# A change to a kernel

A Trainium2 kernel in raw Bass. Each change is traced through the code before it is run; then its result is given, and at the end why.

## The inputs

From the reference program:

~~~python
D_MODEL = 1024
BATCH = 1
SEQ = 512
DEPTH = 2
DEC_BATCH = 8
DEC_SEQ = 8
PAST_LEN = 256
PAGE_SIZE = 128
EPS = 1e-6
DN_HEADS = 4
DN_HEAD_DIM = 128
DN_WIDTH = DN_HEADS * DN_HEAD_DIM
CONV_WIDTH = 4
DN_CHUNK = 64
SWA_GROUPS = ((128, 1), (512, 4), (2048, 16))
N_SWA_GROUPS = len(SWA_GROUPS)
SWA_HEADS = 4
SWA_HEAD_DIM = 64
SWA_WIDTH = N_SWA_GROUPS * SWA_HEADS * SWA_HEAD_DIM
SWA_OUT = SWA_HEADS * SWA_HEAD_DIM
SWA_BLOCK = 128
ROPE_THETA = 10000.0
POOL_WINDOWS = (2, 4, 8, 16)
N_POOL_GROUPS = len(POOL_WINDOWS)
POOL_GROUP = 384
POOL_WIDTH = N_POOL_GROUPS * POOL_GROUP
POOL_BUF = max(POOL_WINDOWS) - 1
N_BRANCH = 3
IN_SIZES = (3 * DN_WIDTH, DN_WIDTH, DN_HEADS, DN_HEADS, 3 * SWA_WIDTH, POOL_WIDTH, N_BRANCH * D_MODEL)
IN_COLS = sum(IN_SIZES)
PEER_KEYS = 128
PEER_EXPERTS = PEER_KEYS * PEER_KEYS
PEER_HEADS = 8
PEER_TOPK = 16
PEER_DKEY = 256
PEER_BLOCK = 128
kernel_name = "hybrid_deltanet_dilated_pool_peer_step"
~~~

The reference program's inputs, by name, type and shape:

~~~text
x_prompt: float32 [1, 512, 1024]
x_sample: float32 [8, 8, 1024]
state_delta: float32 [2, 8, 4, 128, 128]
state_conv: float32 [2, 8, 3, 1536]
cache_win0: float32 [2, 8, 128, 2, 4, 64]
cache_win1: float32 [2, 8, 256, 2, 4, 64]
cache_win2: float32 [2, 8, 256, 2, 4, 64]
state_pool: float32 [2, 8, 15, 1536]
norm_mix: float32 [2, 1024]
w_in: float32 [2, 1024, 8968]
conv_w: float32 [2, 4, 1536]
a_log: float32 [2, 4]
dt_bias: float32 [2, 4]
dn_norm: float32 [2, 128]
w_pool: float32 [2, 4, 384, 384]
pool_scale: float32 [2, 1536]
w_branch: float32 [2, 2304, 1024]
w_out: float32 [2, 1024, 1024]
norm_ffn: float32 [2, 1024]
peer_query: float32 [2, 1024, 2048]
peer_subkeys: float32 [2, 2, 128, 128]
peer_up: float32 [2, 16384, 1024]
peer_down: float32 [2, 16384, 1024]
norm_final: float32 [1024]
~~~

## The kernel

This version passes the check below. Parts that the changes do not touch are left out, as marked.

~~~python
import math
import numpy as np
from contextlib import ExitStack
import concourse.bass as bass
from concourse import mybir
F32 = mybir.dt.float32
U32 = mybir.dt.uint32
ALU = mybir.AluOpType
ACT = mybir.ActivationFunctionType
AX = mybir.AxisListType
D = 1024
DEPTH = 2
SEQ, NB, NT = 512, 8, 8
PAST = 256
EPS = 1e-6
H, HD = 4, 128
QKV = 3 * H * HD
CONV = 4
GROUPS = ((128, 1), (512, 4), (2048, 16))
SLOTS, SD = 4, 64
SW = len(GROUPS) * SLOTS * SD
POOLS = (2, 4, 8, 16)
PG = 384
PW = len(POOLS) * PG
PBUF = max(POOLS) - 1
# ... lines 26 to 32 left out
P = 128
TILES = 5
KT = D // P
NS = NB * NT
TOK = SEQ + NS
HALF = TOK // 2
ROWS = [P, P, P, P, NS]
# ... lines 40 to 44 left out
def cols(n):
    return slice(n * P, n * P + ROWS[n])
_at = 0
CONST = {}
# ... lines 49 to 55 stand in the diff
NEG = -1.0e30
def constants():
    c = np.zeros((P, N_CONST), np.float32)
    def put(name, a):
        o, n = CONST[name]
        c[: a.shape[0], o:o + n] = a.reshape(a.shape[0], -1)
# ... lines 62 to 74 left out
    for _, dil in GROUPS[1:]:
# ... lines 76 to 80 left out
    for _, dil in GROUPS[1:]:
        seg.append((PAST + t - np.arange(PAST)[None]) % dil == 0)
    k = np.arange(32)[None]
    for _, dil in GROUPS:
# ... lines 85 to 88 left out
    ang = pos.astype(np.float32).reshape(TILES, P).T[:, :, None] * inv.astype(np.float32)
    put("cos", np.cos(ang))
    put("sin", np.sin(ang))
    cnt = [1.0 / np.minimum(float(w), np.arange(16) + 1.0) for w in POOLS]
# ... lines 93 to 114 stand in the diff
        self.pe_d = make("pe_d")
        self.pe_e = make("pe_e")
        self.act_a = make("act_a")
        self.act_b = make("act_b")
# ... lines 119 to 123 left out
        self.dve_c = make("dve_c")
# ... lines 125 to 178 stand in the diff
        self.delta_stored = keep("delta_stored")
        self.keys_stored = keep("keys_stored")
        self.merge_in = [keep(f"merge_in{i}") for i in range(MERGE_RING)]
        self.gate_weights = [keep(f"gate_weights{i}") for i in range(GATE_RING)]
# ... lines 183 to 188 left out
AT_MIX, AT_LATE, AT_WORK = 0, 8192, 16384
AT_OC = AT_WORK + 16384
class Room:
    def __init__(self, nc, at, end):
        self.nc, self.at, self.end = nc, at, end
    def __call__(self, name, shape, dt=F32):
        at = self.at
# ... lines 196 to 200 left out
class Link:
    def __init__(self, eng, sem):
        self.eng, self.sem, self.n, self.base = eng, sem, 0, 0
# ... lines 204 to 207 left out
def bc(ap, dim, n):
    v = ap.unsqueeze(dim)
    shape = list(v.shape)
    shape[dim] = n
    return v.broadcast_to(shape)
def table(g, name, rows=P):
    o, n = CONST[name]
    return g.consts[0:rows, o:o + n]
def ident(g, rows=P):
    return table(g, "ident", rows)[:, 0:rows]
def layer(ap, l):
# ... lines 219 to 230 stand in the diff
    if True:
        with nc.Block() as block:
            @block.sync
            def _(sp):
                sp.dma_start(gam[:], gamma.broadcast_to([P, D])).then_inc(s.loaded, 16)
                for to, src in sources:
# ... lines 237 to 242 stand in the diff
                act.wait_ge(s.filled, 1)
# ... lines 244 to 252 left out
                if transposed:
                    for u in range(2 * TILES):
                        n, half = u // 2, u % 2
# ... lines 256 to 272 left out
            if transposed:
                @block.tensor
                def _(pe):
                    for u in range(2 * TILES):
                        n, half = u // 2, u % 2
                        pe.wait_ge(s.dve_b, n + 1)
                        if u >= 4:
                            pe.wait_ge(s.act_c, u - 3)
                        for k in range(4):
                            kk = 4 * half + k
# ... lines 283 to 289 stand in the diff
        pe.wait_ge(free_a, u - BANKS_A + 1)
# ... lines 291 to 294 left out
        last = nc.tensor.matmul(part_b(g, u), weights(k), rhs(k)[:, HALF:TOK], start=k == 0, stop=k == nk - 1)
    last.then_inc(done, 1)
# ... lines 297 to 304 left out
def load_slabs(sp, g, ring, sources, ahead=0):
    slab = (g.s.slab0, g.s.slab1)
    for i, src in enumerate(sources):
# ... lines 308 to 313 left out
def slab_ready(eng, g, i, ahead=0):
# ... lines 315 to 322 left out
def delta_stage(nc, g, t, o, l, slab):
    w_in = layer(t["w_in"], l)
    sb = g.space(AT_LATE)
    zT, cc = sb("zT", [P, 4, TOK]), sb("cc", [P, 12, TOK])
# ... lines 327 to 331 left out
    first = inner.above()
# ... lines 333 to 339 stand in the diff
    s = g.s
    wab = sb("wab", [P, KT, 8])
    ext, tail = sb("ext", [P, 12, EXT]), sb("tail", [P, 12, 27])
    vrows, old, new = sb("vrows", [61, P]), sb("old", [24, QKV]), sb("new", [27, QKV])
# ... lines 344 to 346 left out
    with nc.Block() as block:
        @block.sync
        def _(sp):
            load_slabs(sp, g, ring, slabs, ahead=2)
            sp.wait_ge(s.act_d, 1)
            sp.dma_start(layer(o["conv_p"], l).rearrange("b j c -> (b j) c"), new[0:3]).then_inc(s.stored, 16)
            sp.dma_start(layer(o["conv_s"], l).rearrange("b j c -> (b j) c"), new[3:27]).then_inc(s.stored, 16)
            sp.wait_ge(s.stored, 32)
            sp.wait_ge(s.loaded3, 32)
        @block.tensor
        def _(pe):
            for u in range(16):
# ... lines 359 to 380 left out
                if 0 <= c < NORMED:
# ... lines 382 to 387 left out
                    nc.tensor.matmul(g.ps[:, 5, 0:NS], ones[:], sq[:, c % 4, SEQ:TOK], start=True, stop=True).then_inc(s.pe_e, 1)
                if u == 13:
                    pe.wait_ge(s.dve_b, 1)
                    pe.wait_ge(s.dve_d, NORMED)
                    pe.wait_ge(s.ab_read, 1)
                    for c in range(12):
                        last = nc.tensor.transpose(g.ps[0:27, 5 + c // 4, (c % 4) * P:(c % 4 + 1) * P], tail[:, c, :], ident(g))
# ... lines 395 to 400 stand in the diff
        def _(act):
            act.dma_start(vrows[0:48], layer(t["conv_w"], l).rearrange("w (c p) -> (w c) p", p=P)).then_inc(s.loaded, 16)
            act.dma_start(vrows[48:60], layer(t["pool_scale"].rearrange("l (c p) -> l c p", p=P), l)).then_inc(s.loaded, 16)
            act.dma_start(vrows[60:61], t["dn_norm"][bass.ds(l, 1)]).then_inc(s.loaded, 16)
            act.dma_start(old[:], layer(t["state_conv"], l).rearrange("b j c -> (b j) c")).then_inc(s.loaded, 16)
            act.dma_start(wab[:], rows_of(w_in)[:, :, C_AB:C_AB + 8]).then_inc(s.loaded2, 16)
            act.dma_start(heads[:, 0:4], t["a_log"][bass.ds(l, 1)].broadcast_to([P, 4])).then_inc(s.loaded3, 16)
# ... lines 408 to 490 left out
def heads_of(a, n):
    r = ROWS[n]
    return a[0:r, n * 512:n * 512 + H * r].rearrange("p (h c) -> p h c", h=H)
SQ = 4 * 512 + H * NS
DELTA_STORES = 16 * 5
def delta_chunks(nc, g, t, o, l, zT, cc, vecs, ab, heads, gb, sb, slab):
    s = g.s
    krow, vrow = sb("krow", [P, TILES, 512]), sb("vrow", [P, TILES, 512])
    dec, low, lowm, inv, invT, mid = (sb(n, [P, SQ]) for n in ("dec", "low", "lowm", "inv", "invT", "mid"))
    kbg = sb("kbg", [P, TILES, 512])
    st = sb("st", [P, H, NB, HD])
# ... lines 502 to 508 left out
    row = lambda a, n: a[0:ROWS[n], n, :].rearrange("p (h d) -> p h d", h=H)
    bank = lambda b, r, w: g.ps[0:r, b, 0:H * w].rearrange("p (h c) -> p h c", h=H)
# ... lines 511 to 514 left out
    made = lambda unit: units.index(unit) + 1
# ... lines 516 to 519 left out
    turn = lambda unit: units.index(unit) % 2 if units.index(unit) >= wide else 0
# ... lines 521 to 527 left out
    with nc.Block() as block:
# ... lines 529 to 639 left out
        def _(dve):
# ... lines 641 to 691 left out
            for k, step in enumerate(steps):
# ... lines 693 to 695 left out
                for n, j in step:
# ... lines 697 to 702 stand in the diff
                keep = min(GROUPS[i][0], PAST + NT)
                drop = src.shape[1] + NT - keep
                pool.dma_start(dst[:, 0:keep - NT], src[:, drop:]).then_inc(s.stored2, 16)
# ... lines 706 to 713 left out
            for k, step in enumerate(steps):
                for n, j in step:
# ... lines 716 to 720 left out
                    else:
                        pool.wait_ge(s.pe_a, mixed((n, j - 1)))
                    nc.gpsimd.tensor_tensor(heads_of(lowm, n), heads_of(low, n), bc(level(n, j), 1, H), ALU.mult).then_inc(s.masked, 1)
                    if j == 0:
                        pool.wait_ge(s.masked, made((n, 0)))
                        nc.gpsimd.tensor_tensor(heads_of(invT, n), bc(ident(g, ROWS[n]), 1, H), heads_of(lowm, n), ALU.subtract
# ... lines 727 to 739 stand in the diff
    mean = cl[:].rearrange("p n c -> p (n c)")[:, 0:16].rearrange("p (n h) -> p n h", n=4)
    sd_out = layer(o["delta_s"], l)
    z_of = lambda n: zT[:, :, cols(n)]
    out_bank = lambda n: (3, 1)[n % 2]
    with nc.Block() as block:
        @block.sync
        def _(sp):
            for h in range(H):
                sp.dma_start(st[:, h], layer(t["state_delta"], l)[:, h].rearrange("b d e -> d b e")).then_inc(s.loaded, 16)
            sp.dma_start(slab[:], window_slab(t, l, 0)).then_inc(s.win_slab, 16)
            sp.wait_ge(s.dve_b, 4)
            sp.dma_start(layer(o["delta_p"], l)[0].rearrange("h d e -> d h e"), state[:, 0]).then_inc(s.delta_stored, 16)
            for h in range(H):
                sp.wait_ge(s.dve_c, 2 * h + 2)
                sp.dma_start(sd_out[:, h].rearrange("b d e -> d b e"), st[:, h]).then_inc(s.delta_stored, 16)
        @block.tensor
        def _(pe):
# ... lines 757 to 786 left out
            def turns(n):
# ... lines 788 to 791 left out
                    pe.wait_ge(s.act_a, 5)
# ... lines 793 to 822 stand in the diff
                pe.wait_ge(s.dve_d, 3)
# ... lines 824 to 836 stand in the diff
                    if n >= 2:
                        pe.wait_ge(s.u_copied, n - 1)
                    for h in range(H):
                        last = nc.tensor.matmul(g.ps[:, 6 + n % 2, h * P:(h + 1) * P], heads_of(invT, n)[:, h], row(vrow, n)[:, h],
                                                start=True, stop=True)
                    last.then_inc(s.u_sum, 1)
# ... lines 843 to 852 left out
            sample_carried()
# ... lines 854 to 859 stand in the diff
            turns(1)
# ... lines 861 to 869 left out
            for u in range(2, 2 * H):
# ... lines 871 to 890 stand in the diff
            def turned_w(n):
                act.wait_ge(s.summed, n + 1)
                r = ROWS[n]
                nc.scalar.mul(wT[:, n * 512:n * 512 + H * r], g.ps[:, n % 2, 0:H * r], -1.0).then_inc(s.act_a, 1)
# ... lines 895 to 905 left out
                turned_w(n)
# ... lines 907 to 920 stand in the diff
            act.wait_ge(s.dve_e, 1)
            nc.scalar.activation(rn, rn, ACT.Sqrt).then_inc(s.act_d, 1)
        @block.vector
        def _(dve):
            link = Link(dve, s.link_dve)
            def new_values(n):
                dve.wait_ge(s.x_sum, n)
# ... lines 928 to 996 left out
            for u in range(2, 2 * H):
                sample_state(u)
                if u == 3:
                    dve.wait_ge(s.act_d, 1)
                    dve.wait_ge(s.link_dve, link.base + link.n)
# ... lines 1002 to 1008 stand in the diff
class Gates:
    def __init__(self, nc, g, t, l, sb):
        self.nc, self.g, self.l = nc, g, l
        self.w = rows_of(layer(t["w_in"], l))
        self.rows = layer(t["gate_rows"], l)
        self.ring, self.out = sb("gate_ring", [P, GATE_RING, KT, P]), sb("gate_out", [P, GATE_OUT, TOK])
# ... lines 1015 to 1023 left out
    def project(self, pe, v, bank=7, behind=0):
        nc, g, s = self.nc, self.g, self.g.s
        i, at = v // 2, v % 2 * HALF
# ... lines 1027 to 1034 left out
    def copy(self, act, v, bank=7):
        g, s = self.g, self.g.s
        i, at = v // 2, v % 2 * HALF
        if v % 2 == 0 and (self.l or i >= GATE_OUT):
            act.wait_ge(s.gate_stored[i % GATE_OUT], 16 * (self.l * (GATE_UNITS // GATE_OUT) + i // GATE_OUT))
        act.wait_ge(s.gate_sum, self.l * 2 * GATE_UNITS + v + 1)
# ... lines 1041 to 1047 stand in the diff
    late, sb = g.space(AT_LATE), g.space(AT_WORK)
    vals_s, qkT_s = late("vals_s", [P, SW]), late("qkT_s", [P, 12, NS])
    vals = g.space(AT_VALUES)("vals", [P, 4, SW])
    gates = Gates(nc, g, t, l, sb)
# ... lines 1052 to 1066 stand in the diff
    qk = sb("qk", [P, TILES, 2 * SW])
    tmp = sb("tmp", [P, 2, 4 * 24 * 32])
# ... lines 1069 to 1090 stand in the diff
            for i in range(1, 6):
                if i >= 2:
# ... lines 1093 to 1101 stand in the diff
                pool.wait_ge(s.act_b, 3 * TILES + n + 1)
                if n >= 2:
                    pool.wait_ge(s.dve_a, 2 * (n - 1))
                nc.gpsimd.tensor_tensor(work(n, 2), half(n, 1), trig("sin", n), ALU.mult).then_inc(s.pool_a, 1)
                nc.gpsimd.tensor_tensor(work(n, 3), half(n, 1), trig("cos", n), ALU.mult).then_inc(s.pool_a, 1)
# ... lines 1107 to 1146 left out
        def _(act):
            for i in range(6):
                for n in range(TILES):
# ... lines 1150 to 1154 left out
                    else:
                        nc.scalar.copy(dst[:, 0:WB // 2], g.ps[0:NS, u % 4, 0:WB // 2]).then_inc(s.link_act, 1)
                        nc.scalar.copy(dst[:, WB // 2:WB], g.ps[NS:P, u % 4, 0:WB // 2]).then_inc(s.act_b, 1)
                    if i == 5 and n == 0:
                        act.wait_ge(s.delta_stored, DELTA_STORES * (l + 1))
                    for j in range(3 if i == 5 else 0):
                        v = 3 * n + j
# ... lines 1162 to 1169 stand in the diff
            dve.wait_ge(s.delta_stored, DELTA_STORES * (l + 1))
            for n in range(TILES):
                dve.wait_ge(s.act_b, 3 * TILES + n + 1)
                link(nc.vector.tensor_tensor(work(n, 0), half(n, 0), trig("cos", n), ALU.mult))
                link(nc.vector.tensor_tensor(work(n, 1), half(n, 0), trig("sin", n), ALU.mult))
                dve.wait_ge(s.pool_a, 2 * n + 2)
                nc.vector.tensor_tensor(half(n, 0), work(n, 0), work(n, 2), ALU.subtract).then_inc(s.dve_a, 1)
# ... lines 1177 to 1183 stand in the diff
    units = [(n, h) for n in range(4) for h in range(SLOTS)]
    qT = lambda n, i, h: qkT[(h % 2) * SD:(h % 2 + 1) * SD, 2 * i + h // 2, cols(n)]
    kTt = lambda m0, m1, i, h: qkT[(h % 2) * SD:(h % 2 + 1) * SD, 6 + 2 * i + h // 2, m0 * P:m1 * P]
    def segments(n):
        out, at = [], 0
        for i in range(3):
# ... lines 1190 to 1192 left out
            at += w
        return out, at
    mask = table(g, "amask")
# ... lines 1196 to 1205 stand in the diff
        @block.tensor
# ... lines 1207 to 1303 left out
S_CACHED, S_OWN = 5 * P, QUAD * NT
S_WIDTH = S_CACHED + 3 * S_OWN
S_UNITS = [(half, pair) for half in range(2) for pair in range(2)]
# ... lines 1307 to 1310 left out
    def __init__(self, g, t, l, sb):
        self.g, self.t, self.l = g, t, l
        self.keys = sb("kc", [P, KEY_RING, 5, 256])
        self.values = [sb("vc", [P, QUAD, 5, 256]), sb("vc", [P, QUAD, 5, 256])]
# ... lines 1315 to 1327 left out
def window_samples(nc, g, t, l, vals_s, qkT_s, gates, caches, turned, low, high, slots):
# ... lines 1329 to 1338 left out
    key_group = lambda q: kTc[:, 4 * (q % 10):4 * (q % 10) + 4, :]
# ... lines 1340 to 1345 stand in the diff
        def _(sp):
            for b in range(KEY_RING, NB):
                sp.wait_ge(s.pe_a, (10 * (b - KEY_RING) + 9) // 4 + 1)
                caches.load_keys(sp, b, key_rows[b % KEY_RING])
                if b == KEY_RING + 1:
                    caches.load_values(sp, 1, s.loaded2)
            sp.dma_start(pool_slab(slots, 0), pool_weights(t, l, 0)).then_inc(s.pool_slab, 16)
        @block.tensor
        def _(pe):
# ... lines 1355 to 1366 left out
            def scores(u):
                half, pair = S_UNITS[u]
                bank = score_bank(u)
# ... lines 1370 to 1584 left out
def pool_stage(nc, g, t, o, l, oc, slots, merge):
    s = g.s
    sb, high = g.space(AT_WORK), g.space(AT_OC + PW // P * TOK)
# ... lines 1588 to 1591 left out
    new, old = high("new", [PBUF + NS, PW]), high("old", [NB * PBUF, PW])
# ... lines 1593 to 1601 left out
    with nc.Block() as block:
        @block.sync
        def _(sp):
# ... lines 1605 to 1623 left out
            sp.dma_start(pool_p[0], new[0:PBUF]).then_inc(s.stored, 16)
            for b in range(NB):
                sp.dma_start(pool_s[b, PBUF - NT:], new[PBUF + b * NT:PBUF + (b + 1) * NT]).then_inc(s.stored, 16)
# ... lines 1627 to 1632 stand in the diff
                nc.gpsimd.memset(ext[:, i, :, 0:PBUF], 0.0).then_inc(s.filled, 1)
# ... lines 1634 to 1715 left out
            def rows(k):
                gi = group(k)
                act.wait_ge(s.pe_c, k + 1)
                nc.scalar.copy(new[:, gi * PG:(gi + 1) * PG], g.ps[0:PBUF + NS, 7, 0:PG]).then_inc(s.act_c, 1)
# ... lines 1720 to 1738 left out
        def _(dve):
# ... lines 1740 to 1753 left out
            def means(p):
# ... lines 1755 to 1759 left out
                src, other, span = sums[:, p % 2], spare[:, p % 2], 2
                link(nc.vector.tensor_tensor(src[:, 1:UW], e[:, 1:UW], e[:, 0:UW - 1], ALU.add))
                while span < w:
                    link(nc.vector.tensor_tensor(other[:, 2 * span - 1:UW], src[:, 2 * span - 1:UW], src[:, span - 1:UW - span], ALU.add))
                    src, other, span = other, src, 2 * span
# ... lines 1765 to 1776 left out
            for p in range(POOL_UNITS):
                raw(p)
                if p == 0:
                    old_rows(0)
# ... lines 1781 to 1787 stand in the diff
    def __init__(self, g, t, l, slots):
        self.g, self.l, self.slots = g, l, slots
        self.w_b, self.logits = rows_of(layer(t["w_branch"], l)), layer(t["gate_rows"], l)
# ... lines 1791 to 1796 left out
    def load(self, sp, j):
        sem = self.g.s.merge_in[j % MERGE_RING]
# ... lines 1799 to 1803 left out
class Output:
    ORDER = (4, 0, 1, 2, 3)
    def __init__(self, nc, g, t, l, oc, merge, rows, late):
        self.nc, self.g, self.l, self.merge, self.rows, self.late = nc, g, l, merge, rows, late
        self.src = (g.oa, g.ob, oc)
        self.w_o, self.gamma = rows_of(layer(t["w_out"], l)), t["norm_ffn"][bass.ds(l, 1)]
        sb = g.space(AT_WORK)
        self.merged, self.w_out, self.term = sb("merged", [P, KT, TOK]), sb("w_out", [P, KT, D]), sb("term", [P, TOK])
        self.gam, self.junk, self.ss = sb("gam", [P, D]), sb("junk", [P, D]), sb("ss", [P, 8])
        self.columns = [(j, b) for j in range(KT) for b in range(3)]
        self.units = len(self.columns)
# ... lines 1815 to 1818 left out
    def bank(self, n, i):
        return 7 if n == 4 else 4 + 2 * (n % 2) + i
# ... lines 1821 to 1926 left out
    def __init__(self, room):
        self.places = room[:].rearrange("p (i d) -> p i d", i=LATE)
        parts, at = [], 0
        for shape in ((KT, TOK), (3, KT, P), (2, P), (2, P)):
            n = math.prod(shape)
            names = "abc"[:len(shape)]
            sizes = dict(zip(names, shape))
            parts.append(room[:, at:at + n].rearrange(f"p ({' '.join(names)}) -> p {' '.join(names)}", **sizes))
            at += n
        self.hT, self.ring, self.keys, self.keysT = parts
class Router:
    def __init__(self, nc, g, sb, sc, sc0, ids, gates):
        self.nc, self.g, self.sc, self.sc0, self.ids, self.gates = nc, g, sc, sc0, ids, gates
        self.top, self.at = sb("top", [P, 2, TOPK]), sb("at", [P, 2, TOPK], U32)
        self.atf, self.best = sb("atf", [P, 2, TOPK]), sb("best", [P, TOPK])
        self.pos, self.two = sb("pos", [P, TOPK], U32), sb("two", [P, 2, TOPK], U32)
        self.twof, self.num, self.den = sb("twof", [P, 2, TOPK]), sb("num", [P, 2, TOPK]), sb("den", [P, 2, 2])
        self.cand, self.pick = sb("cand", [P, TOPK * TOPK]), sb("pick", [P, 2, TOPK, TOPK])
# ... lines 1945 to 1995 left out
CHOICES = PH * TOPK
# ... lines 1997 to 2016 left out
def score_expert_stage(nc, g, t, l, rows, sc, sc0, ids, gates, router, late, w_q, out, sb):
# ... lines 2018 to 2039 left out
    with nc.Block() as block:
        @block.sync
        def _(sp):
# ... lines 2043 to 2046 left out
            for u in range(NQ):
                if u >= Q_RING:
                    sp.wait_ge(s.pe_a, asked(u - Q_RING))
                sp.dma_start(late.ring[:, u % Q_RING], w_q(u)).then_inc(unit_ring[u % Q_RING], 16)
            sp.wait_ge(s.normed, 1)
            sp.dma_start(rows[NS:P, 4, :], rows[0:NS, 4, :]).then_inc(s.doubled, 16)
            sp.wait_ge(s.gate_ready, len(HEADS))
            sp.wait_ge(s.routed, len(HEADS))
            sp.dma_start(ids[NS:P, 4, 0:CHOICES // 2], ids[0:NS, 4, CHOICES // 2:]).then_inc(s.doubled, 16)
# ... lines 2056 to 2061 stand in the diff
                elif n < TILES - 1 and c0 % TOPK == 0:
                    pool.wait_ge(s.routed, HEADS.index((n, c0 // TOPK)) + 1)
                for k in range(GROUP):
                    q, c = i * GROUP + k, c0 + k
                    if q == EXTENDED:
                        pool.wait_ge(s.pe_b, NQ)
# ... lines 2068 to 2170 left out
        def _(pe):
# ... lines 2172 to 2220 left out
            for i, (n, c0) in enumerate(BY_GROUP):
# ... lines 2222 to 2234 left out
                for k in range(GROUP):
                    q = i * GROUP + k
                    pe.wait_ge(s.diagonal, q + 1)
# ... lines 2238 to 2240 left out
                    ins.then_inc(s.downs_done, 1)
# ... lines 2242 to 2266 stand in the diff
        g.before = sb("before", [P, 1])
        floor, top = nc.sbuf_base, nc.sbuf_top
        floor = -(-floor // 32) * 32
        g.space = lambda at: Room(nc, floor + 4 * at, top)
        g.ps = ctx.enter_context(nc.psum_tensor("ps", [P, 8, 512], F32))
        with nc.Block() as block:
            @block.sync
            def _(sp):
                sp.dma_start(g.consts[:], t["consts"]).then_inc(s.loaded, 16)
                sp.dma_start(g.x[:, 0:4, :], t["x_prompt"][0].rearrange("(n p) d -> p n d", p=P)).then_inc(s.loaded, 16)
                sp.dma_start(g.x[0:NS, 4, :], t["x_sample"].rearrange("b t d -> (b t) d")).then_inc(s.loaded, 16)
                sp.wait_ge(s.loaded, 48)
            @block.gpsimd
            def _(pool):
# ... lines 2281 to 2287 stand in the diff
            g.oa, g.ob = mix("oa", [P, H, TOK]), mix("ob", [P, 2, TOK])
            slab = g.space(AT_SLAB)("slab", [P, KT, WB])
# ... lines 2290 to 2296 left out
            rows, ids, gates = ffn("rows", [P, TILES, D]), ffn("ids", [P, TILES, CHOICES], U32), ffn("gates", [P, TILES, CHOICES])
# ... lines 2298 to 2303 left out
        with ExitStack() as last:
            rows = g.space(AT_LATE)("rows", [P, TILES, D])
# ... lines 2306 to 2308 left out
                def _(sp):
                    sp.dma_start(o["y_p"][0].rearrange("(n p) d -> p n d", p=P), rows[:, 0:4, :]).then_inc(s.stored, 16)
                    sp.dma_start(o["y_s"].rearrange("b t d -> (b t) d"), rows[0:NS, 4, :]).then_inc(s.stored, 16)
                    sp.wait_ge(s.stored, 32)
# ... lines 2313 to 2317 left out
    rows = min(GROUPS[i][0], SEQ if prompt else PAST + NT)
# ... lines 2319 to 2338 left out
~~~

## The check

Each version is built for the chip and then run in the instruction-level simulator with its race detector on. The run must end, and the outputs must be finite and agree with the reference within bounds. A version can fail by a data race, a semaphore race, a deadlock, NaN or inf, wrong values, a read of memory that it has not written, or a refusal by the build. The simulator fills memory that was never written with NaN and refuses most reads of bytes that still belong to an earlier tile.

## Change 1, to the kernel above

~~~diff
--- before.py
+++ after.py
@@ -49,7 +49,7 @@
 for _name, _n in (("ident", P), ("upper_p", P), ("upper_s", P), ("cap_p", P), ("cap_s", P),
                   ("full_s", P), ("levels", LEVELS * P), ("amask", 256 + 512 + 512), ("smask", 736),
                   ("cos", TILES * 32), ("sin", TILES * 32), ("count", len(POOLS) * 16), ("iota", TOPK),
-                  ("own", NB), ("ident2", NS)):
+                  ("own", NB), ("ident2", NS), ("select", 2 * NS)):
     CONST[_name] = (_at, _n)
     _at += _n
 N_CONST = _at
@@ -93,22 +93,23 @@
     put("count", np.tile(np.stack(cnt)[None], (P, 1, 1)))
     put("iota", np.tile(np.arange(TOPK, dtype=np.float32), (P, 1)))
     put("ident2", i[:, None] % NS == np.arange(NS)[None])
+    token = np.arange(NS)
+    first = 32 * (token % 32 // NT) + token % NT
+    put("select", np.stack([(i[:, None] == first + 24 * a) & (token // 32 == a) for a in range(2)], 1) * 1.0)
     put("own", (i[:, None] // NT == np.arange(NB)[None]) * 1.0)
     return c
 class Semaphores:
-    def __init__(self, make, keep):
+    def __init__(self, make, keep, mixing, experts):
         self.loaded = make("loaded")
         self.loaded2 = make("loaded2")
         self.loaded3 = make("loaded3")
         self.map0 = make("map0")
-        self.map1 = make("map1")
         self.slab0 = make("slab0")
         self.slab1 = make("slab1")
         self.slab_free = make("slab_free")
         self.stored = make("stored")
         self.link_act = make("link_act")
         self.link_dve = make("link_dve")
-        self.link_pool = make("link_pool")
         self.pe_a = make("pe_a")
         self.pe_b = make("pe_b")
         self.pe_c = make("pe_c")
@@ -125,54 +126,52 @@
         self.dve_d = make("dve_d")
         self.dve_e = make("dve_e")
         self.pool_a = make("pool_a")
-        self.pool_b = make("pool_b")
-        self.pool_c = make("pool_c")
-        self.pool_d = make("pool_d")
         self.filled = make("filled")
         self.copied = make("copied")
-        self.numbers = make("numbers")
-        self.paced = make("paced")
-        self.dots_done = make("dots_done")
-        self.downs_done = make("downs_done")
-        self.gelus = make("gelus")
-        self.weighted = make("weighted")
-        self.diagonal = make("diagonal")
         self.summed = make("summed")
-        self.x_copied = make("x_copied")
-        self.gate_in = make("gate_in")
-        self.gate_exp = make("gate_exp")
-        self.gate_ready = make("gate_ready")
-        self.routed = make("routed")
-        self.scored = make("scored")
-        self.doubled = make("doubled")
-        self.values_stored = keep("values_stored")
-        self.gcum = make("gcum")
-        self.masked = make("masked")
-        self.started = make("started")
-        self.inv_sum = make("inv_sum")
-        self.inv_done = make("inv_done")
-        self.u_sum = make("u_sum")
-        self.u_copied = make("u_copied")
-        self.x_sum = make("x_sum")
         self.squared = make("squared")
-        self.w_out_in = make("w_out_in")
-        self.branch_sum = make("branch_sum")
-        self.branch_read = make("branch_read")
-        self.gate_open = make("gate_open")
-        self.merged_done = make("merged_done")
-        self.out_sum = make("out_sum")
-        self.x_added = make("x_added")
-        self.hT_a = make("hT_a")
-        self.hT_b = make("hT_b")
-        self.scored0 = make("scored0")
         self.mean_in = make("mean_in")
         self.rooted = make("rooted")
         self.normed = make("normed")
         self.turned = make("turned")
         self.out_done = make("out_done")
-        self.st_scaled = make("st_scaled")
-        self.ab_read = make("ab_read")
-        self.banks_read = make("banks_read")
+        self.dots_done = experts("dots_done")
+        self.downs_done = experts("downs_done")
+        self.gelus = experts("gelus")
+        self.weighted = experts("weighted")
+        self.diagonal = experts("diagonal")
+        self.x_copied = experts("x_copied")
+        self.gate_in = experts("gate_in")
+        self.gate_exp = experts("gate_exp")
+        self.gate_ready = experts("gate_ready")
+        self.routed = experts("routed")
+        self.scored = experts("scored")
+        self.doubled = experts("doubled")
+        self.w_out_in = experts("w_out_in")
+        self.branch_sum = experts("branch_sum")
+        self.branch_read = experts("branch_read")
+        self.gate_open = experts("gate_open")
+        self.merged_done = experts("merged_done")
+        self.out_sum = experts("out_sum")
+        self.x_added = experts("x_added")
+        self.hT_a = experts("hT_a")
+        self.hT_b = experts("hT_b")
+        self.scored0 = experts("scored0")
+        self.gcum = mixing("gcum")
+        self.masked = mixing("masked")
+        self.started = mixing("started")
+        self.inv_sum = mixing("inv_sum")
+        self.inv_done = mixing("inv_done")
+        self.u_sum = mixing("u_sum")
+        self.u_copied = mixing("u_copied")
+        self.x_sum = mixing("x_sum")
+        self.st_scaled = mixing("st_scaled")
+        self.ab_read = mixing("ab_read")
+        self.banks_read = mixing("banks_read")
+        self.pool_b = mixing("pool_b")
+        self.map1 = mixing("map1")
+        self.paced = mixing("paced")
+        self.values_stored = keep("values_stored")
         self.stored2 = keep("stored2")
         self.pool_slab = keep("pool_slab")
         self.win_slab = keep("win_slab")
@@ -219,12 +218,15 @@
     names = " ".join(f"d{i}" for i in range(len(ap.shape) - 1))
     first = names.split(" ")[0]
     return ap[bass.ds(l, 1)].rearrange(f"a {names} -> (a {first}) {names[len(first) + 1:]}")
-def clear_semaphores(nc, g):
-    with nc.Block() as block:
-        @block.gpsimd
-        def _(pool):
-            for first, last in g.runs:
-                pool.sem_clear(range(first, last + 1))
+def next_semaphores(g):
+    g.turn = 1 - g.turn
+    g.s = g.sets[g.turn]
+def clear_other_set(pool, g):
+    for first, last in g.runs[1 - g.turn]:
+        pool.sem_clear(range(first, last + 1))
+def clear_single(pool, runs):
+    for first, last in runs:
+        pool.sem_clear(range(first, last + 1))
 def norm_stage(nc, g, gamma, rows, sb, transposed=True, sources=()):
     s = g.s
     gam, junk, ss = sb("gam", [P, D]), sb("junk", [P, D]), sb("ss", [P, 8])
@@ -237,6 +239,10 @@
                     sp.dma_start(to, src).then_inc(s.loaded3, 16)
                 if sources:
                     sp.wait_ge(s.loaded3, 16 * len(sources))
+            @block.gpsimd
+            def _(pool):
+                clear_other_set(pool, g)
+                clear_single(pool, g.experts_runs)
             @block.scalar
             def _(act):
                 link = Link(act, s.link_act)
@@ -283,7 +289,7 @@
                             last = nc.tensor.transpose(g.ps[:, u % 4, k * P:k * P + ROWS[n]],
                                                        rows[0:ROWS[n], n, kk * P:(kk + 1) * P], ident(g, ROWS[n]))
                         last.then_inc(s.pe_a, 1)
-    clear_semaphores(nc, g)
+    next_semaphores(g)
 BANKS_A, BANKS_B = 3, 2
 def project(nc, g, pe, u, weights, rhs, nk, done, free_a, free_b):
     if u >= BANKS_A:
@@ -333,7 +339,7 @@
     norm_stage(nc, g, t["norm_mix"][bass.ds(l, 1)], first("rows", [P, TILES, D]), first,
                sources=[(slab_view(ring, i, KT, 512), slabs[i]) for i in range(2)])
     delta_in(nc, g, t, o, l, w_in, zT, cc, vecs, ab, heads, ring, slabs, inner)
-    clear_semaphores(nc, g)
+    next_semaphores(g)
     delta_chunks(nc, g, t, o, l, zT, cc, vecs, ab, heads, gb, chunks, slab)
 NORMED = 2 * H
 def delta_in(nc, g, t, o, l, w_in, zT, cc, vecs, ab, heads, ring, slabs, sb):
@@ -395,6 +401,7 @@
                     last.then_inc(s.pe_d, 1)
         @block.gpsimd
         def _(pool):
+            clear_other_set(pool, g)
             nc.gpsimd.memset(ext[:, :, 0:CONV - 1], 0.0).then_inc(s.filled, 1)
             nc.gpsimd.memset(ab[:], 0.0).then_inc(s.filled, 1)
         @block.scalar
@@ -697,6 +704,7 @@
                     update(n, j)
         @block.gpsimd
         def _(pool):
+            clear_other_set(pool, g)
             heads2 = lambda ap: ap.rearrange("b t v h d -> b t v (h d)")
             for i in range(3):
                 src, dst = heads2(layer(t[f"cache_win{i}"], l)), heads2(layer(o[f"win{i}_s"], l))
@@ -727,13 +735,17 @@
                                                 ).then_inc(s.started, 1)
                 if 0 <= k - 3 < TILES:
                     scale_rows(k - 3)
-    clear_semaphores(nc, g)
+    next_semaphores(g)
+    s = g.s
     state = low[:, 0:1024].rearrange("p (i h e) -> p i h e", i=2, h=H)
     vnew = low[:, 1024:2048].rearrange("p (i h e) -> p i h e", i=2, h=H)
-    ws = low[:, 2048:2048 + H * NS].rearrange("p (h c) -> p h c", h=H)
+    carried_rows, query_rows = vrow[:, 0:2], vrow[:, 2:4]
+    select = table(g, "select").rearrange("p (a c) -> p a c", a=2)
+    window = lambda half, c: slice((half * 4 + c) * NT - 24 * half, (half * 4 + c) * NT - 24 * half + 32)
+    sample_bank = (5, 7)
     u_rows = inv[:, 0:2048].rearrange("p (n h e) -> p n h e", n=4, h=H)
     sample_new = kbg[0:NS, 4].rearrange("p (h e) -> p h e", h=H)
-    kdm = lowm[0:NS, 0:2048].rearrange("p (i b d) -> p i b d", i=2, b=NB)
+    spread_new = lowm[0:NS, 0:2048].rearrange("p (h b e) -> p h b e", h=H, b=4)
     rows_out = kbg[:, 0:2]
     sq, rn, junk = kbg[:, 2, 0:H * NS], kbg[:, 3, 0:H * NS], kbg[:, 3, H * NS:H * NS + HD]
     wT = mid
@@ -793,30 +805,36 @@
                 for h in range(H):
                     last = nc.tensor.transpose(g.ps[:, 0, h * P:(h + 1) * P], rows_out[:, n % 2, h * HD:(h + 1) * HD], ident(g))
                 last.then_inc(s.turned, 1)
+            def sample_rows(of):
+                for half in range(2):
+                    for h in range(H):
+                        for c in range(4):
+                            last = nc.tensor.matmul(g.ps[32 * c:32 * c + 32, sample_bank[half], h * P:(h + 1) * P], of(h)[:, window(half, c)],
+                                                    st[:, h, 4 * half + c], start=True, stop=True)
+                last.then_inc(s.pe_b, 1)
             def sample_carried():
                 pe.wait_ge(s.loaded, 64)
                 pe.wait_ge(s.act_a, 5)
+                pe.wait_ge(s.u_copied, 4)
+                sample_rows(lambda h: wT[:, 2048 + h * NS:2048 + (h + 1) * NS])
+            def sample_queries():
+                pe.wait_ge(s.act_b, 2)
+                sample_rows(lambda h: cc[:, h, SEQ:TOK])
+            def sample_values():
+                for half in range(2):
+                    nc.tensor.matmul(g.ps[0:NS, 6, :], select[:, half], carried_rows[:, half], start=half == 0, stop=False)
                 for h in range(H):
-                    for b in range(NB):
-                        c = h * NS + b * NT
-                        last = nc.tensor.matmul(g.ps[:, 5, c:c + NT], st[:, h, b], wT[:, 2048 + c:2048 + c + NT], start=True, stop=True)
-                last.then_inc(s.pe_b, 1)
-            def sample_values():
-                pe.wait_ge(s.act_b, 1)
-                pe.wait_ge(s.u_copied, 3)
-                for h in range(H):
-                    nc.tensor.matmul(g.ps[0:NS, 6, h * P:(h + 1) * P], heads_of(invT, 4)[:, h], row(vrow, 4)[:, h], start=True, stop=False)
-                    last = nc.tensor.matmul(g.ps[0:NS, 6, h * P:(h + 1) * P], ws[:, h], ident(g), start=False, stop=True)
+                    last = nc.tensor.matmul(g.ps[0:NS, 6, h * P:(h + 1) * P], heads_of(invT, 4)[:, h], row(vrow, 4)[:, h], start=False,
+                                            stop=h == H - 1)
                 last.then_inc(s.pe_b, 1)
             def sample_outputs():
-                pe.wait_ge(s.act_b, 2)
-                pe.wait_ge(s.u_copied, 4)
+                pe.wait_ge(s.act_b, 5)
                 for h in range(H):
                     c = h * NS
                     nc.tensor.matmul(g.ps[:, 7, c:c + NS], sample_new[:, h], heads_of(dec, 4)[:, h], start=True, stop=False)
-                    for b in range(NB):
-                        last = nc.tensor.matmul(g.ps[:, 7, c + b * NT:c + (b + 1) * NT], st[:, h, b], cc[:, h, SEQ + b * NT:SEQ + (b + 1) * NT],
-                                                start=False, stop=b == NB - 1)
+                    for half in range(2):
+                        last = nc.tensor.matmul(g.ps[:, 7, c:c + NS], query_rows[:, half, h * P:(h + 1) * P], select[:, half],
+                                                start=False, stop=half == 1)
                 last.then_inc(s.pe_b, 1)
             def sample_squares():
                 pe.wait_ge(s.act_c, 1)
@@ -824,13 +842,12 @@
                 nc.tensor.matmul(g.ps[:, 2, 0:H * NS], g.ones[:], sq, start=True, stop=True).then_inc(s.pe_e, 1)
             def sample_states(u):
                 h, half = u // 2, u % 2
-                pe.wait_ge(s.pool_a, h + 1)
+                own = slice(32 * half, 32 * half + 32)
+                pe.wait_ge(s.pool_a, half + 1)
                 if u >= 2:
                     pe.wait_ge(s.dve_c, u - 1)
-                for b in range(4):
-                    last = nc.tensor.matmul(g.ps[:, 5 + half, b * P:(b + 1) * P], kdm[:, h % 2, 4 * half + b], sample_new[:, h],
-                                            start=True, stop=True)
-                last.then_inc(s.pe_a, 1)
+                nc.tensor.matmul(g.ps[:, 5 + half, :], krow[own, 4, h * HD:(h + 1) * HD], spread_new[own, h].rearrange("p b e -> p (b e)"),
+                                 start=True, stop=True).then_inc(s.pe_a, 1)
             for n in range(TILES):
                 r = ROWS[n]
                 if n < 4:
@@ -854,6 +871,7 @@
             outputs(1)
             turns(0)
             carried(2)
+            sample_queries()
             sample_values()
             states(2)
             outputs(2)
@@ -871,20 +889,27 @@
                 sample_states(u)
         @block.gpsimd
         def _(pool):
-            def spread(h):
-                nc.gpsimd.tensor_tensor(kdm[:, h % 2], bc(row(krow, 4)[:, h], 1, NB), bc(table(g, "own", NS), 2, HD), ALU.mult
+            clear_other_set(pool, g)
+            def spread(half):
+                own = slice(32 * half, 32 * half + 32)
+                belongs = table(g, "own", NS)[own, 4 * half:4 * half + 4]
+                new = sample_new[own].unsqueeze(2).broadcast_to([32, H, 4, HD])
+                nc.gpsimd.tensor_tensor(spread_new[own], new, belongs.unsqueeze(1).unsqueeze(3).broadcast_to([32, H, 4, HD]), ALU.mult
                                         ).then_inc(s.pool_a, 1)
             def decayed(h):
                 k = 16 + h * NB
                 nc.gpsimd.tensor_tensor(st[:, h], st[:, h], bc(lastg[:, k:k + NB], 2, HD), ALU.mult).then_inc(s.st_scaled, 1)
+            pool.wait_ge(s.pe_b, 2)
+            decayed(0)
+            decayed(1)
+            pool.wait_ge(s.act_b, 5)
+            pool.wait_ge(s.st_scaled, 2)
             spread(0)
+            pool.wait_ge(s.pool_a, 1)
             spread(1)
-            pool.wait_ge(s.pe_b, 3)
-            for h in range(H):
-                decayed(h)
-                if h + 2 < H:
-                    pool.wait_ge(s.pe_a, 2 * h + 2)
-                    spread(h + 2)
+            pool.wait_ge(s.pool_a, 2)
+            decayed(2)
+            decayed(3)
         @block.scalar
         def _(act):
             link = Link(act, s.link_act)
@@ -907,14 +932,18 @@
             squares(0)
             roots(0)
             act.wait_ge(s.pe_b, 1)
-            nc.scalar.copy(ws, bank(5, P, NS)).then_inc(s.act_b, 1)
+            for half in range(2):
+                nc.scalar.copy(carried_rows[:, half], g.ps[:, sample_bank[half], :]).then_inc(s.act_b, 1)
             squares(1)
             roots(1)
             act.wait_ge(s.pe_b, 2)
+            for half in range(2):
+                nc.scalar.copy(query_rows[:, half], g.ps[:, sample_bank[half], :]).then_inc(s.act_b, 1)
+            act.wait_ge(s.pe_b, 3)
             nc.scalar.copy(sample_new, bank(6, NS, HD)).then_inc(s.act_b, 1)
             squares(2)
             roots(2)
-            act.wait_ge(s.pe_b, 3)
+            act.wait_ge(s.pe_b, 4)
             nc.scalar.activation(sq, g.ps[:, 7, 0:H * NS], ACT.Square).then_inc(s.act_c, 1)
             squares(3)
             roots(3)
@@ -1002,7 +1031,7 @@
                     nc.vector.scalar_tensor_tensor(out=g.oa[:, :, cols(4)], in0=g.oa[:, :, cols(4)], scalar=vecs[:, 60:61],
                                                    in1=rn.rearrange("p (h c) -> p h c", h=H), op0=ALU.mult, op1=ALU.mult
                                                    ).then_inc(s.out_done, 1)
-    clear_semaphores(nc, g)
+    next_semaphores(g)
 GATE_UNITS = 3 * KT
 GATE_RING = 3
 GATE_OUT = 2
@@ -1041,7 +1070,7 @@
         self.nc.scalar.copy(self.out[:, i % GATE_OUT, at:at + HALF], g.ps[:, bank, 0:HALF]).then_inc(s.gate_copied, 1)
 AT_VALUES, AT_SLAB = AT_LATE + 1536, AT_LATE + 4608
 AT_CACHES = AT_WORK + 10368
-AT_PROMPT = AT_WORK + 22168
+AT_PROMPT = AT_WORK + 22000
 def window_slab(t, l, i):
     return rows_of(layer(t["w_in"], l))[:, :, C_B + i * WB:C_B + (i + 1) * WB]
 def window_stage(nc, g, t, o, l, slots, slab):
@@ -1052,15 +1081,27 @@
     turned = sb.above()
     qkT = sb("qkT", [P, 12, SEQ])
     window_in(nc, g, t, o, l, slab, vals, vals_s, qkT, qkT_s, gates, sb.above())
-    clear_semaphores(nc, g)
+    next_semaphores(g)
     places = g.space(AT_CACHES)
     caches = Caches(g, t, l, places)
-    window_prompt(nc, g, l, vals, qkT, gates, caches, g.space(AT_PROMPT))
-    clear_semaphores(nc, g)
+    window_prompt(nc, g, o, l, vals, vals_s, qkT, gates, caches, g.space(AT_PROMPT))
+    next_semaphores(g)
     window_samples(nc, g, t, l, vals_s, qkT_s, gates, caches, turned, g.space(AT_VALUES), places, slots)
-    clear_semaphores(nc, g)
+    next_semaphores(g)
 WB = 384
 VALUE_STORES = 16 * 12
+def store_rows(eng, o, l, kv, rows, done):
+    heads2 = lambda ap: ap.rearrange("b t v h d -> b t v (h d)")
+    count = 0
+    for i in range(3):
+        for n in range(3 if i == 0 else 0, 4):
+            at = n * P if i else 0
+            eng.dma_start(heads2(layer(o[f"win{i}_p"], l))[0, at:at + P, kv], rows(n, i)).then_inc(done, 16)
+            count += 16
+        keep = min(GROUPS[i][0], PAST + NT)
+        eng.dma_start(heads2(layer(o[f"win{i}_s"], l))[:, keep - NT:keep, kv], rows(4, i)).then_inc(done, 16)
+        count += 16
+    assert count == VALUE_STORES
 def window_in(nc, g, t, o, l, slab, vals, vals_s, qkT, qkT_s, gates, sb):
     s = g.s
     ring = (slab, sb("ring", [P, KT, WB]))
@@ -1069,22 +1110,8 @@
     half = lambda n, i: qk[0:ROWS[n], n, :].rearrange("p (h a d) -> p h a d", h=24, a=2)[:, :, i]
     trig = lambda name, n: bc(table(g, name, ROWS[n])[:, n * 32:(n + 1) * 32], 1, 24)
     work = lambda n, i: tmp[0:ROWS[n], n % 2, i * 768:(i + 1) * 768].rearrange("p (h d) -> p h d", h=24)
-    heads2 = lambda ap: ap.rearrange("b t v h d -> b t v (h d)")
     value = lambda n: vals[:, n] if n < 4 else vals_s[0:NS]
     turned = lambda n: qkT[:, :, cols(n)] if n < 4 else qkT_s
-    def store_rows(eng, kv, done):
-        count = 0
-        for i in range(3):
-            src = lambda n: (qk[0:ROWS[n], n, SW + i * 256:SW + (i + 1) * 256], value(n)[:, i * 256:(i + 1) * 256])[kv]
-            for n in range(3 if i == 0 else 0, 4):
-                at = n * P if i else 0
-                eng.dma_start(heads2(layer(o[f"win{i}_p"], l))[0, at:at + P, kv], src(n)).then_inc(done, 16)
-                count += 16
-            keep = min(GROUPS[i][0], PAST + NT)
-            eng.dma_start(heads2(layer(o[f"win{i}_s"], l))[:, keep - NT:keep, kv], src(4)).then_inc(done, 16)
-            count += 16
-        assert count == VALUE_STORES
-        return count
     with nc.Block() as block:
         @block.sync
         def _(sp):
@@ -1093,9 +1120,10 @@
                     sp.wait_ge(s.slab_free, i - 1)
                 sp.dma_start(ring[i % 2][:], window_slab(t, l, i)).then_inc((s.slab0, s.slab1)[i % 2], 16)
             sp.wait_ge(s.dve_a, 2 * TILES)
-            store_rows(sp, 0, s.keys_stored)
+            store_rows(sp, o, l, 0, lambda n, i: qk[0:ROWS[n], n, SW + i * 256:SW + (i + 1) * 256], s.keys_stored)
         @block.gpsimd
         def _(pool):
+            clear_other_set(pool, g)
             pool.wait_ge(s.delta_stored, DELTA_STORES * (l + 1))
             for n in range(TILES):
                 r = ROWS[n]
@@ -1162,8 +1190,6 @@
                         act.wait_ge(s.pe_b, v + 1)
                         nc.scalar.copy(turned(n)[:, 4 * j:4 * j + 4, :],
                                        g.ps[:, 4 + v % 4, :].rearrange("p (k c) -> p k c", k=4)[:, :, 0:ROWS[n]]).then_inc(s.act_c, 1)
-            act.wait_ge(s.act_b, 6 * TILES)
-            store_rows(act, 1, s.values_stored)
         @block.vector
         def _(dve):
             link = Link(dve, s.link_dve)
@@ -1177,7 +1203,7 @@
                 nc.vector.tensor_tensor(half(n, 1), work(n, 1), work(n, 3), ALU.add).then_inc(s.dve_a, 1)
 SEG = (0, 256, 768, 1280)
 LEN_S = (128, 256, 256)
-def window_prompt(nc, g, l, vals, qkT, gates, caches, sb):
+def window_prompt(nc, g, o, l, vals, vals_s, qkT, gates, caches, sb):
     s = g.s
     sc, pT = sb("sc", [P, 2, 1280]), sb("pT", [P, 2, 10, P])
     stat = sb("stat", [P, 2, 4])
@@ -1196,10 +1222,13 @@
     with nc.Block() as block:
         @block.sync
         def _(sp):
+            store_rows(sp, o, l, 1, lambda n, i: (vals[:, n] if n < 4 else vals_s[0:NS])[:, i * 256:(i + 1) * 256], s.values_stored)
             sp.wait_ge(s.keys_stored, (l + 1) * VALUE_STORES)
             caches.ahead(sp)
         @block.gpsimd
         def _(pool):
+            clear_other_set(pool, g)
+            clear_single(pool, g.mixing_runs)
             for i in range(len(units)):
                 gates.store(pool, i)
             pool.wait_ge(s.values_stored, (l + 1) * VALUE_STORES)
@@ -1340,6 +1369,7 @@
     with nc.Block() as block:
         @block.gpsimd
         def _(pool):
+            clear_other_set(pool, g)
             for i in range(first_gate // 2, GATE_UNITS):
                 gates.store(pool, i)
         @block.sync
@@ -1627,6 +1657,7 @@
             sp.wait_ge(s.stored, 16 * (2 + NB))
         @block.gpsimd
         def _(pool):
+            clear_other_set(pool, g)
             for i in range(GATE_OUT):
                 pool.wait_ge(s.gate_stored[i], 16 * (l + 1) * (GATE_UNITS // GATE_OUT))
             for i in range(2):
@@ -1781,7 +1812,7 @@
                 means(p)
                 if p % 3 == 2 and p + 1 < POOL_UNITS:
                     old_rows(p // 3 + 1)
-    clear_semaphores(nc, g)
+    next_semaphores(g)
 BRANCHES = ((4, 0), (2, 4), (12, 6))
 MERGE_RING = 3
 class Merge:
@@ -2056,6 +2087,7 @@
             sp.dma_start(gates[NS:P, 4, 0:CHOICES // 2], gates[0:NS, 4, CHOICES // 2:]).then_inc(s.doubled, 16)
         @block.gpsimd
         def _(pool):
+            clear_other_set(pool, g)
             for i, (n, c0) in enumerate(BY_GROUP):
                 if n == TILES - 1 and c0 == 0:
                     pool.wait_ge(s.doubled, 48)
@@ -2242,25 +2274,40 @@
                 if i == TILE_END[n]:
                     pe.wait_ge(s.downs_done, (i + 1) * GROUP)
                     pe.sem_inc(s.summed, 1)
-    clear_semaphores(nc, g)
+    next_semaphores(g)
 def build(nc, t, o):
     with ExitStack() as ctx:
         g = State()
         sb = lambda name, shape, dt=F32: ctx.enter_context(nc.sbuf_tensor(fresh(name), shape, dt))
         numbers = []
-        def keep(name):
-            return ctx.enter_context(nc.semaphore(name))
-        def make(name):
-            sem = keep(name)
-            numbers.append(sem.num)
-            return sem
-        g.s = Semaphores(make, keep)
-        numbers.sort()
-        g.runs, first = [], numbers[0]
-        for a, b in zip(numbers, numbers[1:] + [None]):
-            if b != a + 1:
-                g.runs.append((first, a))
-                first = b
+        def common():
+            made, numbers = {}, []
+            def once(name):
+                if name not in made:
+                    made[name] = ctx.enter_context(nc.semaphore(name))
+                    numbers.append(made[name].num)
+                return made[name]
+            return once, numbers
+        def runs_of(numbers):
+            numbers, runs = sorted(numbers), []
+            first = numbers[0]
+            for a, b in zip(numbers, numbers[1:] + [None]):
+                if b != a + 1:
+                    runs.append((first, a))
+                    first = b
+            return runs
+        (keep, _), (mixing, of_mixing), (experts, of_experts) = common(), common(), common()
+        def one_set(suffix):
+            numbers = []
+            def make(name):
+                sem = ctx.enter_context(nc.semaphore(name + suffix))
+                numbers.append(sem.num)
+                return sem
+            return Semaphores(make, keep, mixing, experts), runs_of(numbers)
+        pairs = [one_set("_0"), one_set("_1")]
+        g.sets, g.runs, g.turn = [made for made, _ in pairs], [runs for _, runs in pairs], 0
+        g.mixing_runs, g.experts_runs = runs_of(of_mixing), runs_of(of_experts)
+        g.s = g.sets[0]
         s = g.s
         g.consts, g.ones = sb("consts_sb", [P, N_CONST]), sb("ones", [P, P])
         g.x, g.pscale = sb("x", [P, TILES, D]), sb("pscale", [P, PW // P])
@@ -2281,7 +2328,7 @@
                 nc.gpsimd.memset(g.ones[:], 1.0).then_inc(s.filled, 1)
                 nc.gpsimd.memset(g.before[:], 0.0).then_inc(s.filled, 1)
                 pool.wait_ge(s.filled, 2)
-        clear_semaphores(nc, g)
+        next_semaphores(g)
         for l in range(DEPTH):
             mix = g.space(AT_MIX)
             g.hT = mix("hT", [P, KT, TOK])
~~~

### Trace

1. The diff, in order.
   - Constants gain `select` (128 columns) and its values.
   - Semaphores split into two alternating sets, the shared groups `mixing` and `experts`, and the kept ones. `link_pool`, `pool_c`, `pool_d` and `numbers` go.
   - `clear_semaphores` becomes `next_semaphores` plus clears by gpsimd at block starts.
   - `delta_chunks` second block: new views of `vrow` and `lowm`; new `sample_rows`, `sample_queries`, `sample_values`, `sample_outputs`, `sample_states`; new gpsimd order; act copies from banks 5 and 7.
   - `AT_PROMPT` moves from 22168 to 22000 words past `AT_WORK`.
   - Value stores move from act in `window_in` to sync in `window_prompt`.
   - `build` allocates the sets and the runs.

2. Set alternation. Setup uses set 0, then turns to 1. Layer 0 has nine blocks: norm (1), delta_in (0), chunks first (1), chunks second (0), window_in (1), prompt (0), samples (1), pool (0), scores (1). Each of the nine has a `clear_other_set`: the diff shows one in every block. Layer 1 begins on 0 and its scores block ends on 0; the final norm uses 1 and clears 0. The last store block uses `s.stored`, and `s = g.s` in `build` was taken while turn was 0. Is that stale? Set 0 was just cleared by the final norm, so `s.stored >= 32` starts from zero. Closed.

3. Does a clear race with a user? The cleared set belongs to the previous block, and the set is used again only after the next block boundary. In `delta_chunks` the name `s` is rebound by `s = g.s` after the first block closes, so the second block's closures see the new set. `Gates`, `Merge` and `Caches` methods that are printed read `self.g.s` when called or take the semaphore as an argument. Nothing stale is printed.

4. Shared groups. `experts` is cleared in the norm block and used in the scores block, once per layer. `mixing` is cleared in `window_prompt`. Is one of its names used in two blocks between clears? `ab_read` appears in delta_in; `masked`, `started` in chunks first; `u_sum`, `u_copied`, `x_sum`, `st_scaled` in chunks second. No printed name appears twice. Uses of `map1`, `paced`, `pool_b` and `banks_read` are in lines left out. The count is two sets of around forty plus shared ones, under the 256 on the core, of which some are reserved.

5. `window` against `select`. Half 0, c=0: columns 0 to 32, sample 0 at offset 0, output row 0. Half 0, c=3: 24 to 56, sample 3 at row 96. Half 1, c=0: 32-24 = 8 to 40, sample 4's column 32 is offset 24, row 24. Half 1, c=3: 32 to 64, sample 7's column 56 at row 96+24 = 120. `first` for token 56 is 32*3+0 = 96, plus 24 gives 120, with `token // 32 == 1`. They match, and no slice passes 64. All 128 rows and 512 columns of both banks are written, so zero weights multiply finite numbers.

6. `sample_rows` operands: `lhsT` [128, 32], `rhs` [128, 128], output partitions 32c at 0/32/64/96, legal column tiles. Each matmul has start and stop, so cleared bits in a bank and quadrant lose nothing. Orientation: `wT` columns transposed times `st` gives token rows by e, with the minus sign already in `wT`.

7. Banks 5 and 7. Bank 7 last held u for n=3; `pe.wait_ge(s.u_copied, 4)` covers its reader. Could that wait hang? `act_a` 5 is already required there, and the u matmuls come before; the lines that increment `u_copied` are left out, and nothing printed makes them depend on `sample_carried`. `sample_queries` waits `act_b` 2, i.e. both carried copies, before overwriting 5 and 7. `sample_values` has no wait, but follows that wait on the same queue; bank 6 was freed by `u_copied` 4.

8. Accumulation in bank 6. `select[:, 0]` has start over 64 partitions and 512 columns; `select[:, 1]` adds; then four head products with start False add into their 128 columns. No second start intervenes. In bank 7 each head starts after the previous head is complete, the harmless order by the written-bit rule in the Trainium skill's PSUM page.

9. `act_b` and `pe_b` counts. Act: pe_b 1, two copies (2); pe_b 2, two copies (4); pe_b 3, `sample_new` (5); pe_b 4, square. PE: carried 1, queries 2, values 3, outputs 4 after `act_b` 5. The queries copy comes before `squares(2)`, as the old `sample_new` copy did, and PE issues queries and values before `states(2)`. No cycle among these. A hidden vector line that waited `pe_b` 3 for the output would now be early; the unchanged lines are not printed, though the chain through `act_c`, `pe_e` and `act_d` is.

10. `vrow` tiles 0 to 3 are overwritten by act after `pe_b` 1. Their readers are the u matmuls, which finish earlier on PE, since the Trainium skill's tensor engine page states that matmuls complete in program order. Tile 4 stays intact for `sample_values`.

11. Gpsimd. `decayed(0)` runs after `pe_b` 2, when carried and queries have both read `st`. `lastg` is written in hidden code. Spreads wait `act_b` 5 for `sample_new`. Shapes [32, 4, 4, 128]: partition plus three free dims, which the three 3-D patterns hold. Both operands start at 0 or 32 alike. `pool_a` is 1 then 2; PE waits `half + 1`. u=0 waits 1, u=1 waits 2, u=2 to 7 need no more.

12. `sample_states`: K=32, `krow[own]` and `spread_new[own]` share partitions; output columns b*128+e. A token of another sample is zero through `own`. Bank 5 was freed by `act_b` 3, bank 6 by 5, both waited for; reuse waits `dve_c` u-1. Matches the old product with the mask moved.

13. Value stores. Sync reads `vals` and `vals_s` after the block boundary. The prompt only reads them, and gpsimd still waits `values_stored` before the block ends, so `AT_VALUES` is not reused early. Twelve stores, 192 = `VALUE_STORES`.

14. Space. Constants add 512 bytes to every region; `AT_PROMPT` drops 672 bytes, so the prompt's top falls by 160. Between the starts `AT_CACHES` and `AT_PROMPT` there are 11632 words. Other regions' totals cannot be formed.

15. Forecast. The riskiest new access is the query product overwriting banks 5 and 7, closed by `pe.wait_ge(s.act_b, 2)`; the remaining doubt is in hidden users of shared semaphores and in space. No printed line leads to a failure, so a pass is expected.

Verdict before the run: it passes the check (chance of passing: 77 in 100).

### Result

The version passed the check. It also gave the right result on a Trainium2 chip.

## Why change 1 passed

A near version failed with a semaphore race:

~~~text
SemaphoreRace: SP (I-2237) increments semaphore 199:loaded_1 from 0 to 16 but is not ordered after Pool (I-2504), which cleared it: on hardware the increment may land before that and be discarded.
~~~

From that version to this one:

~~~diff
--- before.py
+++ after.py
@@ -737,4 +737,5 @@
                     scale_rows(k - 3)
     next_semaphores(g)
+    s = g.s
     state = low[:, 0:1024].rearrange("p (i h e) -> p i h e", i=2, h=H)
     vnew = low[:, 1024:2048].rearrange("p (i h e) -> p i h e", i=2, h=H)
~~~

The easiest place to break is the second block of `delta_chunks`. The function binds `s = g.s` once, and `next_semaphores(g)` changes `g.turn` and `g.s`, not the local `s`. The added `s = g.s` makes the second block's closures use the new set.

In layer 0 the turn is 1 for the norm block, 0 for `delta_in`, 1 for the first chunk block and 0 for the second. There `clear_other_set(pool, g)` clears `g.runs[1 - g.turn]`, which is set 1. With the rebinding, `s.loaded` is `loaded_0`, which this block does not clear.

The near version lacks that line. Its `s` is still set 1, so SP's `sp.dma_start(st[:, h], ...).then_inc(s.loaded, 16)` raises `loaded_1` while Pool clears set 1 in the same block, with nothing between them. The message names `199:loaded_1`, "from 0 to 16", and a Pool clear that the increment is not ordered after. Likely these are the first `st` load and that block's clear; the message prints no source lines.

The rule that an increment must be ordered after the clear comes from the message. That each set is cleared while the other is in use comes from the code. The message says that on hardware such an increment may be discarded; `pe.wait_ge(s.loaded, 64)` could then wait for ever (not run). The passing version also gave the right result on a chip.

The trace in hindsight. The forecast was right. Step 3 decided it: it named the rebinding by `s = g.s` and what it does for the second block, which is exactly what the near version lacks. Step 2's turns recount correctly, nine blocks a layer.

Step 4's "two sets of around forty" is loose: the printed `make` lines with the five left-out ones, if each is a `make`, give 35 a set.

Steps 4, 7, 9, 11, 13 and 14 leaned on left-out lines: other users of the shared groups, the increments of `u_copied`, vector waits, the writer of `lastg`, uses of `vals`, and the cache sizes. The pass settles these for the checked run, the space doubt included.

To carry over. When a clear between blocks is replaced by two alternating semaphore sets, check every function that spans a switch for a local name still bound to the old set, because the next block clears that set while it runs.
